# A change to a kernel

A Trainium2 kernel in Tile. Each change is traced through the code before it is run; then its result is given, and at the end why.

## The inputs

From the reference program:

~~~python
D_MODEL = 1024
BATCH = 1
SEQ = 1024
DEPTH = 1
MLA_HEADS = 8
MLA_Q_LORA = 256
MLA_KV_LORA = 128
MLA_NOPE = 64
MLA_ROPE = 32
MLA_V = 64
ROPE_THETA = 10000.0
Q_BLOCK = 128
GDN_HEADS = 4
GDN_DK = 128
GDN_DV = 128
GDN_CONV = 5
GDN_CHUNK = 64
D_FF = 4 * D_MODEL
EPS = 1e-6
MLA_WIDTH = MLA_HEADS * MLA_V
GDN_QK = GDN_HEADS * GDN_DK
GDN_WIDTH = GDN_HEADS * GDN_DV
GDN_QKV = 2 * GDN_QK + GDN_WIDTH
IN_SPLITS = (MLA_Q_LORA, MLA_KV_LORA, MLA_ROPE, GDN_QKV,
             GDN_HEADS, GDN_HEADS, GDN_HEADS, GDN_HEADS,
             GDN_WIDTH, D_MODEL, D_MODEL)
D_IN = (MLA_Q_LORA + MLA_KV_LORA + MLA_ROPE + GDN_QKV + 4 * GDN_HEADS
        + GDN_WIDTH + 2 * D_MODEL)
kernel_name = "hybrid_mla_gdn_gated_merge_encoder"
_drawn_inputs = setup_inputs
def setup_inputs(seed: int = 0) -> dict:
    key = jax.random.key(seed)
    ks = jax.random.split(key, 24)
    f32 = jnp.float32
    def nrm(k, shape, fan_in):
        return jax.random.normal(k, shape, f32) * (fan_in ** -0.5)
    def gain(k, shape):
        return 1.0 + 0.01 * jax.random.normal(k, shape, f32)
    x = jax.random.normal(ks[0], (BATCH, SEQ, D_MODEL), f32)
    offset = jax.random.randint(ks[1], (BATCH, 1), 0, 1024, dtype=jnp.int32)
    positions = (jnp.arange(SEQ, dtype=jnp.int32)[None, :] + offset).astype(jnp.int32)
    a_f = jax.random.uniform(ks[10], (DEPTH, GDN_HEADS), f32, 1.0, 16.0)
    a_b = jax.random.uniform(ks[11], (DEPTH, GDN_HEADS), f32, 1.0, 16.0)
    dt_f = jnp.exp(jax.random.uniform(ks[12], (DEPTH, GDN_HEADS), f32, math.log(1e-3), math.log(1e-1)))
    dt_b = jnp.exp(jax.random.uniform(ks[13], (DEPTH, GDN_HEADS), f32, math.log(1e-3), math.log(1e-1)))
    return {
        "x": x,
        "positions": positions,
        "norm1_w": gain(ks[2], (DEPTH, D_MODEL)),
        "w_in": nrm(ks[3], (DEPTH, D_MODEL, D_IN), D_MODEL),
        "q_norm_w": gain(ks[4], (DEPTH, MLA_Q_LORA)),
        "w_uq": nrm(ks[5], (DEPTH, MLA_Q_LORA, MLA_HEADS * (MLA_NOPE + MLA_ROPE)), MLA_Q_LORA),
        "kv_norm_w": gain(ks[6], (DEPTH, MLA_KV_LORA)),
        "w_ukv": nrm(ks[7], (DEPTH, MLA_KV_LORA, MLA_HEADS * (MLA_NOPE + MLA_V)), MLA_KV_LORA),
        "conv_w": nrm(ks[8], (DEPTH, GDN_CONV, GDN_QKV), GDN_CONV),
        "a_log_f": jnp.log(a_f),
        "dt_bias_f": dt_f + jnp.log(-jnp.expm1(-dt_f)),
        "a_log_b": jnp.log(a_b),
        "dt_bias_b": dt_b + jnp.log(-jnp.expm1(-dt_b)),
        "gdn_norm_w": gain(ks[9], (DEPTH, GDN_DV)),
        "w_proj_a": nrm(ks[14], (DEPTH, MLA_WIDTH, D_MODEL), MLA_WIDTH),
        "w_proj_b": nrm(ks[15], (DEPTH, GDN_WIDTH, D_MODEL), GDN_WIDTH),
        "w_out": nrm(ks[16], (DEPTH, D_MODEL, D_MODEL), D_MODEL),
        "norm2_w": gain(ks[17], (DEPTH, D_MODEL)),
        "w_ff1": nrm(ks[18], (DEPTH, D_MODEL, D_FF), D_MODEL),
        "w_ff2": nrm(ks[19], (DEPTH, D_FF, D_MODEL), D_FF),
        "final_norm_w": gain(ks[20], (D_MODEL,)),
    }
def setup_inputs(seed=0):
    import zlib
    import numpy as np
    out = dict(_drawn_inputs(seed))
    spreads = {}
    factors = {'norm1_w': 8.0,
     'q_norm_w': 29.255,
     'kv_norm_w': 32.392,
     'a_log_b': 4.549,
     'gdn_norm_w': 38.088,
     'norm2_w': 37.686,
     'final_norm_w': 35.236}
    for name, (base, spread) in spreads.items():
        noise = np.random.default_rng([zlib.crc32(name.encode()), seed]).standard_normal(out[name].shape)
        drawn = base * np.exp(spread * noise) if base else spread * noise
        out[name] = __import__('jax').numpy.asarray(drawn.astype(out[name].dtype))
    for name, factor in factors.items():
        out[name] = (out[name] * factor).astype(out[name].dtype)
    return out
~~~

## The kernel

This version passes the check below. Parts that the changes do not touch are left out, as marked.

~~~python
import math
from contextlib import ExitStack
import numpy as np
import concourse.bass as bass
import concourse.tile as tile
from concourse import mybir
from concourse._compat import with_exitstack
from concourse.masks import make_identity
F32 = mybir.dt.float32
F32R = mybir.dt.float32r
I32 = mybir.dt.int32
AF = mybir.ActivationFunctionType
ALU = mybir.AluOpType
AX = mybir.AxisListType
PSUM = bass.MemoryType.PSUM
DRAM = bass.MemoryType.DRAM
D = 1024
S = 1024
DFF = 4096
NH = 8
H = 4
C = 128
N = S // C
EPS = 1e-6
SCALE = 1.0 / math.sqrt(96.0)
GMIN = -120.0
MAGIC = 12582912.0
HALF = 512
ZAT = 8
NUNIT = 32
NFILL = 5
class Mem:
    def __init__(self, pool, tag, n):
        self.pool, self.tag, self.n = pool, tag, n
        self.live, self.k, self.peak = 0, 0, 0
    def alloc(self, r=False):
        self.live += 1
        self.k += 1
        self.peak = max(self.peak, self.live)
        assert self.live <= self.n, "no room"
        t = self.pool.tile([128, 1024], F32R if r else F32, tag=self.tag,
                           name=f"{self.tag}{self.k}", bufs=self.n)
        return Buf(self, t, r)
    def pair(self):
        return self.alloc(True), self.alloc(True)
class Buf:
    def __init__(self, mem, t, r):
        self.mem = mem
        self.r = t if r else None
        self.ap = t.bitcast(F32) if r else t
    def free(self):
        self.mem.live -= 1
def bc(ap, n):
    return ap.unsqueeze(2).to_broadcast([ap.shape[0], ap.shape[1], n])
def bcm(ap, n):
    return ap.unsqueeze(1).to_broadcast([ap.shape[0], n, ap.shape[1]])
@with_exitstack
def block_kernel(ctx: ExitStack, tc: tile.TileContext, xT, pos, cpar, gpar, w_in, w_uq, w_ukv,
                 w_proj, w_out, w_ff1, w_ff2, out, dbg=None):
    nc = tc.nc
    V, G, A, T = nc.vector, nc.gpsimd, nc.scalar, nc.tensor
    cp = ctx.enter_context(tc.tile_pool(name="cp", bufs=1))
    wp = ctx.enter_context(tc.tile_pool(name="wp", bufs=1))
    psA = ctx.enter_context(tc.tile_pool(name="psA", bufs=2, space=PSUM))
    psB = ctx.enter_context(tc.tile_pool(name="psB", bufs=4, space=PSUM))
    dr = ctx.enter_context(tc.tile_pool(name="dr", bufs=1, space=DRAM))
    def dump(name, ap):
        if dbg is not None and name in dbg:
            nc.sync.dma_start(dbg[name], ap)
    up = ctx.enter_context(tc.tile_pool(name="up", bufs=1))
    mem, fill = Mem(up, "u", NUNIT), Mem(up, "f", NFILL)
    bp = ctx.enter_context(tc.tile_pool(name="bp", bufs=1))
    sp = ctx.enter_context(tc.tile_pool(name="sp", bufs=1))
    def big(name):
        return bp.tile([128, 4096], F32, tag="b", name=name)
    def pa(name):
        return psA.tile([128, 1024], F32, tag="A", name=name)
    def pb(name):
        return psB.tile([128, 512], F32, tag="B", name=name)
    ident = cp.tile([128, 128], F32, name="ident")
    make_identity(nc, ident)
    ones = cp.tile([128, 128], F32, name="ones")
    V.memset(ones, 1.0)
    par = cp.tile([128, cpar.shape[1]], F32, name="par")
    nc.sync.dma_start(par, cpar)
    gp = cp.tile([64, 2], F32, name="gp")
    nc.sync.dma_start(gp, gpar)
    N1, N2, NF, QN, KVN, GN, CW, FREQ, PHI = 0, 8, 16, 24, 26, 27, 28, 88, 89
    def pcol(i):
        return par[:, i:i + 1]
    eps_t = cp.tile([128, 4], F32, name="eps_t")
    V.memset(eps_t[:, 0:1], EPS)
    V.memset(eps_t[:, 1:2], 128.0 * EPS * EPS)
    V.memset(eps_t[:, 2:3], 1.0)
    def wtile(src, name, eng=None):
        raw = wp.tile([128, 1024], F32, tag="wraw", name=f"{name}_r", bufs=3)
        nc.sync.dma_start(raw, src)
        hi = wp.tile([128, 1024], F32R, tag="whi", name=f"{name}_h", bufs=2)
        A.copy(hi, raw)
        lo = wp.tile([128, 1024], F32R, tag="wlo", name=f"{name}_l", bufs=2)
        (eng or V).tensor_tensor(lo, raw, hi.bitcast(F32), ALU.subtract)
        return hi, lo
    HS = [slice(0, HALF), slice(HALF, 2 * HALF)]
    def mm_pass(ps, w, x, start, stop):
        for sl in HS:
            T.matmul(ps[:, sl], w, x[:, sl], start=start, stop=stop)
    def mm3(ps, w, k0, xs):
        n = len(xs)
        for k, x in enumerate(xs):
            wk = w[0][:, (k0 + k) * 128:(k0 + k + 1) * 128]
            mm_pass(ps, wk, x[0].r, k == 0, False)
            mm_pass(ps, wk, x[1].r, False, False)
        for k, x in enumerate(xs):
            mm_pass(ps, w[1][:, (k0 + k) * 128:(k0 + k + 1) * 128], x[0].r, False, k == n - 1)
    def split(h, l, src, eng=V):
        A.copy(h.r, src)
        eng.tensor_tensor(l.r, src, h.ap, ALU.subtract)
    def sum_bc(tiles, name):
        ps = pa(name)
        for i, t in enumerate(tiles):
            for hf in range(2):
                T.matmul(ps[:, hf * HALF:(hf + 1) * HALF], ones, t[:, hf * HALF:(hf + 1) * HALF],
                         start=i == 0, stop=i == len(tiles) - 1)
        return ps
    nosync = mybir.DependencyInfo(mybir.DependencyClass.NoSync, mybir.DependencyReason.DATA)
    def rsqrt(dst, ps, scale, eps, m, t, after=None, eng=V):
        if after is not None:
            pre = A.preload_act_table_set("natural_log_exp_and_others")
            tc.add_manual_dep(pre.ins, after.ins.name, nosync, reason="table")
        ln = A.activation(dst, ps, AF.Ln, bias=eps, scale=scale)
        if after is not None:
            tc.add_manual_dep(ln.ins, pre.ins.name, nosync, reason="table")
        A.activation(dst, dst, AF.Exp, scale=-0.5)
        A.activation(t, dst, AF.Square)
        A.activation(m, ps, AF.Identity, bias=eps, scale=scale)
        eng.tensor_tensor(t, t, m, ALU.mult)
        eng.tensor_scalar(t, t, -0.5, 1.5, ALU.mult, ALU.add)
        eng.tensor_tensor(dst, dst, t, ALU.mult)
    cnt = [0]
    def half(name):
        cnt[0] += 1
        return sp.tile([128, 512], F32, tag="s", name=f"{name}{cnt[0]}", bufs=4)
    def rsqrt_bc(dst, ps, scale, eps, after=None, eng=V):
        for i, sl in enumerate(HS):
            rsqrt(dst.ap[:, sl], ps[:, sl], scale, eps, half("m"), half("t"),
                  None if i else after, eng)
    xt = []
    for k in range(8):
        xt.append(mem.alloc())
        nc.sync.dma_start(xt[k].ap, xT[k * 128:(k + 1) * 128, :])
    wz = [wtile(w_in[0], "wi0", G), wtile(w_in[1], "wi1", G)]
    psn = [pb("ps_n1a"), pb("ps_n1b")]
    acc = fill.alloc()
    for k in range(8):
        sq = acc if k == 0 else fill.alloc()
        last = A.activation(sq.ap, xt[k].ap, AF.Square)
        if 0 < k < 7:
            V.tensor_tensor(acc.ap, acc.ap, sq.ap, ALU.add)
            sq.free()
    for sl, ps in zip(HS, psn):
        T.matmul(ps, ones, acc.ap[:, sl], start=True, stop=False)
    for sl, ps in zip(HS, psn):
        T.matmul(ps, ones, sq.ap[:, sl], start=False, stop=True)
    acc.free()
    sq.free()
    r1 = fill.alloc()
    for i in range(2):
        rsqrt(r1.ap[:, HS[i]], psn[i], 1.0 / D, eps_t[:, 0:1], half("m"), half("t"),
              None if i else last)
    pz = [pa("ps_z0"), pa("ps_z1")]
    xs = []
    for k in range(8):
        x = xt[k].ap
        V.scalar_tensor_tensor(x, x, pcol(N1 + k), r1.ap, ALU.mult, ALU.mult)
        h, l = mem.pair()
        split(h, l, x, G if k % 2 else V)
        xt[k].free()
        xs.append((h, l))
        wk = slice(k * 128, (k + 1) * 128)
        for ps, w in zip(pz, wz):
            mm_pass(ps, w[0][:, wk], h.r, k == 0, False)
            mm_pass(ps, w[0][:, wk], l.r, False, False)
            mm_pass(ps, w[1][:, wk], h.r, False, k == 7)
    r1.free()
    wi = [0]
    def z_tile():
        i = wi[0]
        wi[0] += 1
        if i < 2:
            return pz[i]
        w = wtile(w_in[i], f"wi{i}", G)
        ps = pa(f"ps_z{i}")
        mm3(ps, w, 0, xs)
        return ps
    def conv_tile(dst, ch, slow=False):
        z = z_tile()
        if slow:
            zt = fill.alloc()
            A.copy(zt.ap, z)
            z = zt.ap
        c = CW + ch * 5
        A.activation(dst, z, AF.Copy, scale=pcol(c + 2))
        for t in (0, 1, 3, 4):
            o = t - 2
            d0, d1 = max(0, -o), S - max(0, o)
            V.scalar_tensor_tensor(dst[:, d0:d1], z[:, d0 + o:d1 + o], pcol(c + t),
                                   dst[:, d0:d1], ALU.mult, ALU.add)
        if slow:
            zt.free()
        A.activation(dst, dst, AF.Silu)
    kT = [mem.alloc() for _ in range(H)]
    kn = cp.tile([128, 32], F32, name="kn")
    d_ks = dr.tile([H, 128, 1024], F32, name="d_ks")
    d_vs = dr.tile([H, 128, 1024], F32, name="d_vs")
    def stack(src, h, dram):
        t = fill.alloc()
        for q in range(2):
            pst = pb(f"ps_st{h}_{q}")
            for n in range(4):
                o = (q * 4 + n) * C
                T.transpose(pst[:, n * C:(n + 1) * C], src.ap[:, o:o + C], ident)
            A.copy(t.ap[:, HS[q]], pst)
        A.dma_start(dram[h], t.ap)
        return t
    def k_tile(h, slow=False):
        conv_tile(kT[h].ap, 4 + h, slow)
        t = stack(kT[h], h, d_ks)
        for n in range(N):
            ins = A.activation(t.ap[:, n * C:(n + 1) * C], t.ap[:, n * C:(n + 1) * C], AF.Square,
                               accum_out=kn[:, h * N + n:h * N + n + 1])
        t.free()
        return ins
    for h in range(2):
        k_tile(h, True)
    ps = z_tile()
    zm = mem.alloc()
    A.copy(zm.ap, ps)
    d_misc = dr.tile([16, 1024], F32, name="d_misc")
    G.dma_start(d_misc, zm.ap[0:16, :])
    for h in range(2, H):
        last = k_tile(h)
    vl1, vl2 = mem.alloc(), mem.alloc()
    (i_gc, i_be, i_r, i_kd, i_cw, i_br, i_a, i_b, i_c, i_s0, i_s1, i_s2) = range(12)
    def L(i, p=slice(0, 64), c=slice(None)):
        t = vl1 if i < 8 else vl2
        return t.ap.rearrange("p (q c) -> p q c", q=8)[p, i % 8, c]
# ... lines 247 to 252 left out
    A.activation(tb, tb, AF.Exp, scale=-1.0)
# ... lines 254 to 263 left out
    sm = cp.tile([64, 4], F32, name="sm")
# ... lines 265 to 271 left out
    rk = cp.tile([128, 64], F32, name="rk")
    rt = cp.tile([128, 64], F32, name="rt")
# ... lines 274 to 281 left out
    A.activation(kd, gc, AF.Exp, scale=-1.0, bias=sm[:, 1:2])
# ... lines 283 to 290 left out
    st = cp.tile([128, 6, 64], F32, name="st")
    V.tensor_copy(st, psv[:, 0:384].rearrange("p (a b) -> p a b", a=6))
    V.tensor_scalar(st[:, i_gc, :], st[:, i_gc, :], -1.0, None, ALU.mult)
    dg = cp.tile([64, 64], F32, name="dg")
# ... lines 295 to 297 left out
    egl = cp.tile([128, 64], F32, name="egl")
# ... lines 299 to 305 left out
    d_vl = dr.tile([4, 64, 128], F32, name="d_vl")
    for q, i in enumerate((i_s0, i_s1, i_s2, i_gc)):
        G.dma_start(d_vl[q], L(i))
    sv = cp.tile([128, 3, 64], F32, name="sv")
# ... lines 310 to 312 left out
    d_rt = dr.tile([2, 128, 1024], F32, name="d_rt")
# ... lines 314 to 343 left out
    d_g = dr.tile([H, N, 2, 64, 64], F32, name="d_g")
    Gv = []
    for h in range(H):
        t = mem.alloc()
        for q in range(2):
            psg = pb(f"ps_g{h}_{q}")
            for n in range(4):
                kc = kT[h].ap[:, (q * 4 + n) * C:(q * 4 + n + 1) * C]
                T.matmul(psg[:, n * C:(n + 1) * C], kc, kc, start=True, stop=True)
            A.copy(t.ap[:, HS[q]], psg)
        Gv.append(t.ap.rearrange("p (n c) -> p n c", n=N))
        for f in range(2):
            G.dma_start(d_g[h, :, f].rearrange("n a b -> a n b"),
                        Gv[h][f * 64:(f + 1) * 64, :, f * 64:(f + 1) * 64])
    SY = big("SY")
# ... lines 359 to 361 left out
    for q in range(4):
        a0 = q * 16
        sdt = mem.alloc()
        sd, sy = sdt.ap.rearrange("p (a b) -> p a b", a=16), SYv[:, a0:a0 + 16, :]
        V.tensor_tensor(sd, bc(sv[:, 0, a0:a0 + 16], 64), bcm(sv[:, 0, :], 16), ALU.subtract)
        V.tensor_scalar(sd, sd, 0.0, None, ALU.min)
        A.activation(sd, sd, AF.Exp)
        V.tensor_tensor(sy, sy, sd, ALU.mult)
        V.tensor_tensor(sy, sy, bc(sv[:, 1, a0:a0 + 16], 64), ALU.mult)
        V.tensor_tensor(sy, sy, bcm(sv[:, 2, :], 16), ALU.mult)
        G.affine_select(out=sy, in_=sy, pattern=[[1, 16], [-1, 64]], base=a0, channel_multiplier=0,
                        compare_op=ALU.is_gt, fill=0.0)
        sdt.free()
    G.memset(SY[:, ::65], 1.0)
    dump("sy0", SY)
    krs = mem.alloc()
    d_kr = dr.tile([64, 1024], F32, name="d_kr")
    G.tensor_tensor(zm.ap[q64], zm.ap[q64], an, ALU.mult)
    A.copy(krs.ap[64:96, :], zm.ap[96:128, :])
    A.copy(krs.ap[96:128, :], zm.ap[64:96, :])
    G.tensor_tensor(krs.ap[q64], krs.ap[q64], zm.ap[q64], ALU.add)
    A.dma_start(d_kr, krs.ap[q64])
# ... lines 384 to 386 left out
    for h in range(H):
        conv_tile(vT[h].ap, 8 + h, slow=True)
    for h in range(H):
        stack(vT[h], h, d_vs).free()
    for t in vT:
        t.free()
    tp = mem.alloc()
    for j in range(1, 63):
        m = 63 - j
        t = tp.ap[:, 0:m * j].rearrange("p (a b) -> p a b", a=m)
        V.tensor_tensor(t, SYv[:, j + 1:64, j:j + 1].to_broadcast([128, m, j]),
                        SYv[:, j:j + 1, 0:j].to_broadcast([128, m, j]), ALU.mult)
        V.tensor_tensor(SYv[:, j + 1:64, 0:j], SYv[:, j + 1:64, 0:j], t, ALU.add)
    tp.free()
    dump("sy1", SY)
    d_x = dr.tile([128, 64, 64], F32, name="d_x")
    A.dma_start(d_x, SYv)
    d_z = dr.tile([20, 128, 1024], F32, name="d_z")
    ng = [0]
    def gate():
        i = ng[0]
        ng[0] += 1
        ps = z_tile()
        t = fill.alloc()
        A.activation(t.ap, ps, AF.Silu if i < 4 else AF.Sigmoid)
        A.dma_start(d_z[i], t.ap)
        t.free()
    d_q = dr.tile([NH, 128, 1024], F32, name="d_q")
    d_k = dr.tile([NH // 2, 128, 1024], F32, name="d_k")
    d_v = dr.tile([8, 128, 512], F32, name="d_v")
    def lora_norm(count, dim, wcol, name):
        tiles = []
        ps = None
        for i in range(count):
            pz_ = z_tile()
            t = fill.alloc()
            A.copy(t.ap, pz_)
            tiles.append(t)
        ps = pa(name)
        for i, t in enumerate(tiles):
            for sl in HS:
                sq = half("q")
                A.activation(sq, t.ap[:, sl], AF.Square)
                T.matmul(ps[:, sl], ones, sq, start=i == 0, stop=i == count - 1)
        r = fill.alloc()
        rsqrt_bc(r, ps, 1.0 / dim, eps_t[:, 0:1], eng=G)
        res = []
        for i, t in enumerate(tiles):
            G.tensor_scalar(t.ap, t.ap, pcol(wcol + i), 1.0, ALU.mult, ALU.mult)
            G.tensor_tensor(t.ap, t.ap, r.ap, ALU.mult)
            hh, ll = mem.pair()
            split(hh, ll, t.ap, G)
            t.free()
            res.append((hh, ll))
        r.free()
        return res
    cqn = lora_norm(2, 256, QN, "ps_cq")
    gate()
    gate()
    ckn = lora_norm(1, 128, KVN, "ps_ck")[0]
    tabs = [mem.alloc(), mem.alloc()]
    for i in range(2):
        nc.sync.dma_start(tabs[i].ap, d_rt[i])
    for h in range(NH):
        if h % 4 == 0:
            wq = wtile(w_uq[h // 4], f"wq{h}", G)
        psq = pa(f"ps_q{h}")
        mm3(psq, wq, (h % 4) * 2, cqn)
        t = fill.alloc()
        A.copy(t.ap, psq)
        G.tensor_tensor(t.ap, t.ap, tabs[h % 2].ap, ALU.mult)
        A.dma_start(d_q[h], t.ap)
        t.free()
        if h % 2:
            gate()
    wkv = wtile(w_ukv, "wkv", G)
    for h in range(NH // 2):
        psk = pa(f"ps_kk{h}")
        mm3(psk, wkv, h, [ckn])
        t = fill.alloc()
        A.copy(t.ap, psk)
        A.dma_start(d_k[h], t.ap)
        t.free()
    for kb in range(8):
        ks = slice(kb * 128, (kb + 1) * 128)
        psv = pb(f"ps_vv{kb}")
        for i, (a, b) in enumerate(((0, 0), (0, 1), (1, 0))):
            T.matmul(psv, ckn[a].r[:, ks], wkv[b][:, 512:1024], start=i == 0, stop=i == 2)
        t = half("v")
        A.copy(t, psv)
        A.dma_start(d_v[kb], t)
    for a, b in cqn + [ckn]:
# ... lines 479 to 482 left out
    while ng[0] < ZAT:
        gate()
    d_gc = d_vl[3]
    OFv = []
    for i in range(2):
# ... lines 488 to 490 left out
        for p0, b0, j0 in ((64, i * 16, 0), (0, 32 + i * 16, 64)):
            p = slice(p0, p0 + 64)
            A.dma_start(odv[p], d_gc[b0:b0 + 16, j0:j0 + 64].unsqueeze(0)
                              .to_broadcast([64, 16, 64]))
            V.tensor_tensor(odv[p], bc(st[p, i_gc, b0:b0 + 16], 64), odv[p], ALU.add)
            A.activation(odv[p], odv[p], AF.Exp, scale=-1.0)
            for e in range(2):
                V.tensor_tensor(ofv[p, e * 8:(e + 1) * 8], Gv[i * 2 + e][p, :, j0:j0 + 64],
                                odv[p, e * 8:(e + 1) * 8], ALU.mult)
            V.tensor_tensor(ofv[p], ofv[p], bc(st[p, i_br, b0:b0 + 16], 64), ALU.mult)
        OFv.append(ofv)
        od.free()
    for h in range(H):
# ... lines 504 to 506 left out
    ZF, ZB = [], []
    ZFb = big("ZF")
    def z_assemble(g):
        bs = slice(g * 8, (g + 1) * 8)
        zb = mem.alloc()
        ZF.append(ZFb[:, g * 1024:(g + 1) * 1024].rearrange("p (b c) -> p b c", b=8))
        ZB.append(zb.ap.rearrange("p (b c) -> p b c", b=8))
        zf, zb = ZF[g], ZB[g]
        xx, tx = fill.alloc(), fill.alloc()
        xf, x2_ = (xx.ap.rearrange("p (t b c) -> p t b c", t=2, b=8)[:, i] for i in range(2))
        tt = tx.ap.rearrange("p (t b c) -> p t b c", t=2, b=8)[:, 0]
# ... lines 518 to 523 left out
        of = OFv[g // 2][:, (g % 2) * 8:(g % 2 + 1) * 8]
        ptz, ptx = pb(f"ptz{g}"), pb(f"ptx{g}")
        for b in range(8):
            o = slice(b * 64, (b + 1) * 64)
            T.transpose(ptz[lo, o], xf[lo, b, :], ident[lo, lo])
            T.matmul(ptz[hi, o], xf[hi, b, :], ident[hi, hi], start=True, stop=True)
            T.matmul(ptx[hi, o], zb[hi, b, hi], ident[hi, hi], start=True, stop=True)
        pz3 = ptz.rearrange("p (b c) -> p b c", b=8)
        A.copy(zf[lo, :, lo], pz3[lo])
        V.tensor_copy(zf[hi, :, hi], pz3[hi])
        A.copy(x2_[hi], ptx.rearrange("p (b c) -> p b c", b=8)[hi])
        pt1 = pb(f"pt1{g}")
        for b in range(8):
            o = slice(b * 64, (b + 1) * 64)
            T.matmul(pt1[lo, o], of[hi, b, :], zf[hi, b, hi], start=True, stop=True)
            T.matmul(pt1[hi, o], of[lo, b, :], zb[lo, b, lo], start=True, stop=True)
        V.tensor_tensor(tt, pt1.rearrange("p (b c) -> p b c", b=8), bc(st[:, i_r, bs], 64), ALU.mult)
        pt2 = pb(f"pt2{g}")
        for b in range(8):
            o = slice(b * 64, (b + 1) * 64)
            T.matmul(pt2[lo, o], xf[lo, b, :], tt[lo, b, :], start=True, stop=True)
            T.matmul(pt2[hi, o], x2_[hi, b, :], tt[hi, b, :], start=True, stop=True)
        p23 = pt2.rearrange("p (b c) -> p b c", b=8)
        A.mul(zf[lo, :, hi], p23[lo], -1.0)
        A.mul(zb[hi, :, lo], p23[hi], -1.0)
        V.tensor_tensor(zf, zf, bc(st[:, i_be, bs], 128), ALU.mult)
        V.tensor_tensor(zb, zb, bc(st[:, i_be, 32 + g * 8:40 + g * 8], 128), ALU.mult)
        xx.free()
        tx.free()
    for g in range(4):
        z_assemble(g)
        gate()
    mem.live -= 2
    qT = [mem.alloc() for _ in range(H)]
    for h in range(H):
        conv_tile(qT[h].ap, h, slow=True)
    while ng[0] < 20:
        gate()
    for h, l in xs:
        h.free()
        l.free()
    KST, VST = [mem.alloc() for _ in range(H)], [mem.alloc() for _ in range(H)]
    for h in range(H):
        nc.sync.dma_start(VST[h].ap, d_vs[h])
        nc.sync.dma_start(KST[h].ap, d_ks[h])
    def nh(lst, n, h):
        return lst[h].ap[:, n * C:(n + 1) * C]
    KQ = []
    for n2 in range(N // 2):
        psq = pa(f"ps_kq{n2}")
        for n in (2 * n2, 2 * n2 + 1):
            cs = slice(n * C, (n + 1) * C)
            for h in range(H):
                o = (n % 2) * 512 + h * 128
                T.matmul(psq[:, o:o + 128], kT[h].ap[:, cs], qT[h].ap[:, cs], start=True, stop=True)
        t = mem.alloc()
        rcol = st[:, i_r, 0:32].rearrange("p (h n) -> p n h", h=H)[:, 2 * n2:2 * n2 + 2, :]
        V.tensor_tensor(t.ap.rearrange("p (n h c) -> p n h c", n=2, h=H),
                        psq.rearrange("p (n h c) -> p n h c", n=2, h=H),
                        rcol.unsqueeze(3).to_broadcast([128, 2, H, C]), ALU.mult)
        KQ.append(t)
    OT = [mem.alloc().ap for _ in range(H)]
    state = [None, None]
    hsl = [slice(h * 128, (h + 1) * 128) for h in range(H)]
    prep = {}
    def scan_prep(step, d):
        n = step if d == 0 else N - 1 - step
        cs = slice(n * C, (n + 1) * C)
        t0 = fill.alloc()
        ar, qs = t0.ap[:, 0:512], t0.ap[:, 512:1024]
        arv = ar.rearrange("p (h c) -> p h c", h=H)
        src = d_gc.rearrange("(d h n) c -> d n h c", d=2, h=H)[d, n]
        nc.sync.dma_start(arv, src.unsqueeze(0).to_broadcast([128, H, C]))
        if step:
            A.activation(qs, ar, AF.Exp)
            for h in range(H):
                G.tensor_tensor(qs[:, hsl[h]], qs[:, hsl[h]], qT[h].ap[:, cs], ALU.mult)
        sg = 1 if d == 0 else -1
        G.affine_select(out=arv, in_=arv, pattern=[[0, H], [sg, C]], base=0,
                        channel_multiplier=-sg, compare_op=ALU.is_ge, fill=-1e6)
        for h in range(H):
            c = d * 32 + h * N + n
            A.activation(ar[:, hsl[h]], ar[:, hsl[h]], AF.Exp, bias=st[:, i_gc, c:c + 1])
        V.tensor_tensor(ar, ar, KQ[n // 2].ap[:, (n % 2) * 512:(n % 2 + 1) * 512], ALU.mult)
        prep[step, d] = t0, ar, qs
    def st_k(c):
        step, d, n, cs, cols = c["key"]
        c["t1"] = mem.alloc()
        c["R"], c["vn"] = c["t1"].ap[:, 0:512], c["t1"].ap[:, 512:1024]
        if step:
            pk = pb(f"ps_k{d}_{n}")
            for h in range(H):
                T.matmul(pk[:, hsl[h]], kT[h].ap[:, cs], state[d][:, hsl[h]], start=True, stop=True)
            for h in range(H):
                V.scalar_tensor_tensor(c["R"][:, hsl[h]], pk[:, hsl[h]],
                                       st[:, i_cw, cols[h]:cols[h] + 1], nh(VST, n, h),
                                       ALU.mult, ALU.add)
    def st_v(c):
        step, d, n, cs, cols = c["key"]
        Zd = ZF if d == 0 else ZB
        pv = pb(f"ps_v{d}_{n}")
        for h in range(H):
            T.matmul(pv[:, hsl[h]], Zd[h][:, n, :], c["R"][:, hsl[h]] if step else nh(VST, n, h),
                     start=True, stop=True)
        if step < N - 1:
            V.tensor_tensor(c["R"].rearrange("p (h c) -> p h c", h=H),
                            pv.rearrange("p (h c) -> p h c", h=H),
                            bc(st[:, i_kd, cols[0]:cols[3] + 1:N], 128), ALU.mult)
        A.copy(c["vn"], pv)
    def st_s(c):
        step, d, n, cs, cols = c["key"]
        c["S"] = state[d]
        if step == N - 1:
            return
        pd = pb(f"ps_d{d}_{n}")
        for h in range(H):
            T.matmul(pd[:, hsl[h]], nh(KST, n, h), c["R"][:, hsl[h]], start=True, stop=True)
        Sn = half("S")
        if step:
            for h in range(H):
                V.scalar_tensor_tensor(Sn[:, hsl[h]], state[d][:, hsl[h]],
                                       egl[:, cols[h]:cols[h] + 1], pd[:, hsl[h]],
                                       ALU.mult, ALU.add)
        else:
            V.tensor_copy(Sn, pd)
        state[d] = Sn
    def st_o(c):
        step, d, n, cs, cols = c["key"]
        t0, ar, qs = prep.pop((step, d))
        po = pa(f"ps_o{d}_{n}")
        for h in range(H):
            if step:
                T.matmul(po[:, hsl[h]], c["S"][:, hsl[h]], qs[:, hsl[h]], start=True, stop=False)
            T.matmul(po[:, hsl[h]], c["vn"][:, hsl[h]], ar[:, hsl[h]], start=not step, stop=True)
        for h in range(H):
            if step < N // 2:
                A.copy(OT[h][:, cs], po[:, hsl[h]])
            else:
                V.tensor_tensor(OT[h][:, cs], OT[h][:, cs], po[:, hsl[h]], ALU.add)
        t0.free()
        c["t1"].free()
    qk = {}
    def load_head(h):
        odd = h % 2
        q, k = fill.alloc(), fill.alloc()
        nc.sync.dma_start(q.ap, d_q[h])
        nn, rp = slice(odd * 64, odd * 64 + 64), slice(64 - odd * 64, 128 - odd * 64)
        nc.sync.dma_start(k.ap[nn], d_k[h // 2, nn])
        nc.sync.dma_start(k.ap[rp], d_kr)
        qk[h] = mem.pair(), mem.pair()
        for x, (a, b) in zip((q, k), qk[h]):
            split(a, b, x.ap, G)
            x.free()
    Ps, PTs = {}, {}
    def attn_scores(h, qb):
        (qh, ql), (kh, kl) = qk[h]
        qsl = slice(qb * 128, (qb + 1) * 128)
        pss = pa(f"ps_s{h}_{qb}")
        for i, (a, b) in enumerate(((qh, kh), (qh, kl), (ql, kh))):
            for sl in HS:
                T.matmul(pss[:, sl], a.r[:, qsl], b.r[:, sl], start=i == 0, stop=i == 2)
        sx = sp.tile([128, 2], F32, tag="sx", name=f"sx{h}_{qb}", bufs=6)
        V.tensor_reduce(sx[:, 0:1], pss, AX.X, ALU.max, negate=True)
        P = mem.alloc()
        A.activation(P.ap, pss, AF.Exp, bias=sx[:, 0:1], accum_out=sx[:, 1:2])
        V.reciprocal(sx[:, 1:2], sx[:, 1:2])
        G.tensor_scalar(P.ap, P.ap, sx[:, 1:2], 1.0, ALU.mult, ALU.mult)
        Ps[h, qb] = P
        if qb == N - 1:
            for p in qk.pop(h):
                for t in p:
                    t.free()
    def attn_transpose(h, qb):
        qp, qq = divmod(qb, 2)
        if qq == 0:
            PTs[h, qp] = [mem.pair() for _ in range(2)]
        P = Ps.pop((h, qb))
        for kg in range(2):
            pt = pb(f"ps_pt{h}_{qb}_{kg}")
            for k in range(4):
                ko = (kg * 4 + k) * 128
                T.transpose(pt[:, k * 128:(k + 1) * 128], P.ap[:, ko:ko + 128], ident)
            p3 = pt.rearrange("p (k c) -> p k c", k=4)
            hh, ll = PTs[h, qp][kg]
            hv, hf_, lv = (x.rearrange("p (k c) -> p k c", k=4)[:, :, qq * 128:(qq + 1) * 128]
                           for x in (hh.r, hh.ap, ll.r))
            A.copy(hv, p3)
            V.tensor_tensor(lv, p3, hf_, ALU.subtract)
        P.free()
    def attn_out(h, qp):
        nope, rope = slice(0, 64), slice(64, 128)
        if h % 2:
            nope, rope = rope, nope
        PT = PTs.pop((h, qp))
        pso = pb(f"ps_pv{h}_{qp}")
        for kg in range(2):
            for k in range(4):
                kb = kg * 4 + k
                for i in range(2):
                    T.matmul(pso[:, 0:256], VC[kb].r[:, h * 128:(h + 1) * 128],
                             PT[kg][i].r[:, k * 256:(k + 1) * 256],
                             start=kb == 0 and i == 0, stop=kb == 7 and i == 1)
            for t in PT[kg]:
                t.free()
        tmp = sp.tile([128, 256], F32, tag="so", name=f"so{h}_{qp}", bufs=2)
        A.copy(tmp[nope], pso[rope, 0:256])
        V.tensor_tensor(OA[h // 2][nope, qp * 256:(qp + 1) * 256], pso[nope, 0:256],
                        tmp[nope], ALU.add)
    for d in range(2):
        scan_prep(0, d)
    for step in range(N):
        if step == N - 1:
            for t in KQ + KST:
                t.free()
            load_head(0)
        cc = []
        for d in range(2):
            n = step if d == 0 else N - 1 - step
            cc.append({"key": (step, d, n, slice(n * C, (n + 1) * C),
                               [d * 32 + h * N + n for h in range(H)])})
        for i, f in enumerate((st_k, st_v, st_s, st_o)):
            for c in cc:
                f(c)
            if i == 1 and step + 1 < N:
                for d in range(2):
                    scan_prep(step + 1, d)
    for t in VST + kT:
        t.free()
    mem.live -= 4
    d_s = dr.tile([H, 128, 1024], F32, name="d_s")
    for h in range(H):
        A.activation(qT[h].ap, qT[h].ap, AF.Square, scale=128.0 * math.sqrt(EPS))
        nc.sync.dma_start(d_s[h], qT[h].ap)
        qT[h].free()
    def delta_norm(h):
        o = OT[h]
        t1 = fill.alloc()
        nc.sync.dma_start(t1.ap, d_s[h])
        ps = pa(f"ps_on{h}")
        for sl in HS:
            sq = half("o")
            A.activation(sq, o[:, sl], AF.Square)
            T.matmul(ps[:, sl], ones, sq, start=True, stop=False)
            T.matmul(ps[:, sl], ones, t1.ap[:, sl], start=False, stop=True)
        r = fill.alloc()
        rsqrt_bc(r, ps, 1.0 / 128.0, eps_t[:, 1:2])
        V.scalar_tensor_tensor(o, o, pcol(GN), r.ap, ALU.mult, ALU.mult)
        nc.sync.dma_start(t1.ap, d_z[h])
        G.tensor_tensor(o, o, t1.ap, ALU.mult)
        t1.free()
        r.free()
    VC = []
    def load_v(kb):
        raw = half("v")
        nc.sync.dma_start(raw, d_v[kb])
        t = mem.alloc(True)
        VC.append(t)
        p4 = raw.rearrange("p (e t v) -> p e t v", t=2, v=64)
        v5 = t.r.rearrange("p (e t c) -> p e t c", t=2, c=128)
        f5 = t.ap.rearrange("p (e t c) -> p e t c", t=2, c=128)
        for t in range(2):
            hs, ls = (slice(0, 64), slice(64, 128)) if t == 0 else (slice(64, 128), slice(0, 64))
            A.copy(v5[:, :, t, hs], p4[:, :, t, :])
            G.tensor_tensor(v5[:, :, t, ls], p4[:, :, t, :], f5[:, :, t, hs], ALU.subtract)
    OAb = big("OA")
    OA = [OAb[:, i * 1024:(i + 1) * 1024] for i in range(4)]
    items = [(h, qb) for h in range(NH) for qb in range(N)]
    LEAD, LAG = 2, 1
    for i in range(-LEAD, len(items) + LAG):
        if 0 <= i + LEAD < len(items):
            h, qb = items[i + LEAD]
            attn_scores(h, qb)
            if qb == 4 and h + 1 < NH:
                load_head(h + 1)
        if i == -1:
            for kb in range(8):
                load_v(kb)
        if 0 <= i < len(items):
            attn_transpose(*items[i])
            if items[i][1] == 5 and items[i][0] % 2 == 0:
                delta_norm(items[i][0] // 2)
        if i >= LAG and items[i - LAG][1] % 2:
            h, qb = items[i - LAG]
            attn_out(h, qb // 2)
    for t in VC:
        t.free()
    oab = []
    for src in OA + OT:
        a, b = mem.pair()
        split(a, b, src)
        oab.append((a, b))
    mem.live -= 4
    mg = []
    for m in range(8):
        w = wtile(w_proj[m], f"wp{m}")
        sg = [fill.alloc(), fill.alloc()]
        for i in range(2):
            nc.sync.dma_start(sg[i].ap, d_z[4 + i * 8 + m])
        for i in range(2):
            ps = pa(f"ps_p{m}_{i}")
            mm3(ps, w, i * 4, oab[i * 4:i * 4 + 4])
            V.tensor_tensor(sg[i].ap, ps, sg[i].ap, ALU.mult)
        G.tensor_tensor(sg[0].ap, sg[0].ap, sg[1].ap, ALU.add)
        a, b = mem.pair()
        split(a, b, sg[0].ap)
        sg[0].free()
        sg[1].free()
        mg.append((a, b))
    for a, b in oab:
        a.free()
        b.free()
    YB = big("YB")
    Y = [YB[:, i * 1024:(i + 1) * 1024] for i in range(4)] + [fill.alloc().ap for _ in range(4)]
    x2 = []
    xsq = fill.alloc()
    for m in range(8):
        w = wtile(w_out[m], f"wo{m}")
        nc.sync.dma_start(Y[m], xT[m * 128:(m + 1) * 128, :])
        ps = pa(f"ps_w{m}")
        mm3(ps, w, 0, mg)
        V.tensor_tensor(Y[m], ps, Y[m], ALU.add)
        for hf in range(2):
            sl = slice(hf * HALF, (hf + 1) * HALF)
            if m == 0:
                A.activation(xsq.ap[:, sl], Y[m][:, sl], AF.Square)
            else:
                sq = half("q")
                A.activation(sq, Y[m][:, sl], AF.Square)
                G.tensor_tensor(xsq.ap[:, sl], xsq.ap[:, sl], sq, ALU.add)
        a, b = mem.pair()
        A.activation(a.r, Y[m], AF.Copy, scale=pcol(N2 + m))
        V.scalar_tensor_tensor(b.r, Y[m], pcol(N2 + m), a.ap, ALU.mult, ALU.subtract)
        x2.append((a, b))
    for a, b in mg:
        a.free()
# ... lines 859 to 861 left out
    ps = sum_bc([xsq.ap], "ps_n2")
    xsq.free()
    r2 = fill.alloc()
    rsqrt_bc(r2, ps, 1.0 / D, eps_t[:, 0:1])
    NG = 8
    us = {}
    def ff1(g):
        us[g] = []
        for i in range(4):
            f = g * 4 + i
            w = wtile(w_ff1[f], f"w1_{f}")
            ps = pa(f"ps_f{f}")
            mm3(ps, w, 0, x2)
            a, b = mem.pair()
            for hf in range(2):
                sl = slice(hf * HALF, (hf + 1) * HALF)
                t = half("t")
                V.scalar_tensor_tensor(t, ps[:, sl], 0.0, r2.ap[:, sl], ALU.max, ALU.mult)
                A.activation(a.r[:, sl], t, AF.Square)
                V.tensor_tensor(t, t, t, ALU.mult)
                V.tensor_tensor(b.r[:, sl], t, a.ap[:, sl], ALU.subtract)
            us[g].append((a, b))
    def ff2(g):
        for mp in range(4):
            w = wtile(w_ff2[g * 4 + mp], f"w2_{g}_{mp}")
            for mm in range(2):
                m = mp * 2 + mm
                ps = pa(f"ps_y{g}_{m}")
                mm3(ps, w, mm * 4, us[g])
                V.tensor_tensor(Y[m], ps, Y[m], ALU.add)
        for a, b in us[g]:
            a.free()
            b.free()
# ... lines 895 to 905 left out
        sq = xsq if m == 0 else mem.alloc()
# ... lines 907 to 917 left out
def _blocks(w, kt=8):
    k, m = w.shape
    return np.ascontiguousarray(w.reshape(k // 128, 128, m // 128, 128).transpose(2, 1, 0, 3)
                                .reshape(m // 128, 128, k))
def _layout(i):
# ... lines 923 to 936 left out
    cpar[64:128, 88] = np.tile(inv, 4)
# ... lines 938 to 971 left out
_ORDER = ["xT", "pos", "cpar", "gpar", "w_in", "w_uq", "w_ukv", "w_proj", "w_out", "w_ff1", "w_ff2"]
def kernel(**inputs):
    import concourse.bacc as bacc
    from concourse.bass_utils import run_bass_kernel_spmd
    arrays = _layout(inputs)
    nc = bacc.Bacc("TRN2", target_bir_lowering=False, num_devices=1)
    args = [nc.dram_tensor(n, arrays[n].shape, mybir.dt.from_np(arrays[n].dtype),
                           kind="ExternalInput").ap() for n in _ORDER]
    out = nc.dram_tensor("outT", (D, S), F32, kind="ExternalOutput").ap()
    with tile.TileContext(nc) as tc:
        block_kernel(tc, *args, out)
    r = run_bass_kernel_spmd(nc, [arrays], core_ids=[0])
    return np.ascontiguousarray(r.results[0]["outT"].T)[None]
~~~

## The check

Each version is built for the chip and then run in the instruction-level simulator with its race detector on. The run must end, and the outputs must be finite and agree with the reference within bounds. A version can fail by a data race, a semaphore race, a deadlock, NaN or inf, wrong values, a read of memory that it has not written, or a refusal by the build. The simulator fills memory that was never written with NaN and refuses most reads of bytes that still belong to an earlier tile. Tile gives a tile its slot at its first write; tiles of one tag take their slots in the order in which the code first writes them, while other ready work may be reordered; a deadlock over slots is found when the kernel is built. The race detector takes semaphore waits and drains, with what follows from them, as order. Queue order serves between TensorE's matmuls and transposes, except in the row-tile case below; on another engine it does not order a compute instruction's write after an earlier compute instruction's read, whatever the distance. It also counts as data races, when nothing orders them, two engines on one PSUM bank and 32-partition quadrant, reads included; two matmuls from different row tiles of one tiling mode into one bank and quadrant; and two Pool instructions in which different Q7 cores both read or both write the same 16 partitions, the cores being counted from each operand's start partition. A wait on an engine's compute instruction covers its earlier compute instructions. Most reads of SBUF or PSUM bytes last written under another tensor's name are refused, padding included.

## Change 1, to the kernel above

~~~diff
--- before.py
+++ after.py
@@ -29,6 +29,8 @@
 ZAT = 8
 NUNIT = 32
 NFILL = 5
+HQ = 1
+DQ = 5
 class Mem:
     def __init__(self, pool, tag, n):
         self.pool, self.tag, self.n = pool, tag, n
@@ -123,13 +125,15 @@
                          start=i == 0, stop=i == len(tiles) - 1)
         return ps
     nosync = mybir.DependencyInfo(mybir.DependencyClass.NoSync, mybir.DependencyReason.DATA)
+    def ln_exp_table(after):
+        pre = A.preload_act_table_set("natural_log_exp_and_others")
+        tc.add_manual_dep(pre.ins, after.ins.name, nosync, reason="table")
+        def before(ins):
+            tc.add_manual_dep(ins.ins, pre.ins.name, nosync, reason="table")
+        return before
     def rsqrt(dst, ps, scale, eps, m, t, after=None, eng=V):
-        if after is not None:
-            pre = A.preload_act_table_set("natural_log_exp_and_others")
-            tc.add_manual_dep(pre.ins, after.ins.name, nosync, reason="table")
-        ln = A.activation(dst, ps, AF.Ln, bias=eps, scale=scale)
-        if after is not None:
-            tc.add_manual_dep(ln.ins, pre.ins.name, nosync, reason="table")
+        before = ln_exp_table(after) if after is not None else lambda ins: None
+        before(A.activation(dst, ps, AF.Ln, bias=eps, scale=scale))
         A.activation(dst, dst, AF.Exp, scale=-0.5)
         A.activation(t, dst, AF.Square)
         A.activation(m, ps, AF.Identity, bias=eps, scale=scale)
@@ -408,9 +412,10 @@
         ng[0] += 1
         ps = z_tile()
         t = fill.alloc()
-        A.activation(t.ap, ps, AF.Silu if i < 4 else AF.Sigmoid)
+        ins = A.activation(t.ap, ps, AF.Silu if i < 4 else AF.Sigmoid)
         A.dma_start(d_z[i], t.ap)
         t.free()
+        return ins
     d_q = dr.tile([NH, 128, 1024], F32, name="d_q")
     d_k = dr.tile([NH // 2, 128, 1024], F32, name="d_k")
     d_v = dr.tile([8, 128, 512], F32, name="d_v")
@@ -426,10 +431,10 @@
         for i, t in enumerate(tiles):
             for sl in HS:
                 sq = half("q")
-                A.activation(sq, t.ap[:, sl], AF.Square)
+                last = A.activation(sq, t.ap[:, sl], AF.Square)
                 T.matmul(ps[:, sl], ones, sq, start=i == 0, stop=i == count - 1)
         r = fill.alloc()
-        rsqrt_bc(r, ps, 1.0 / dim, eps_t[:, 0:1], eng=G)
+        rsqrt_bc(r, ps, 1.0 / dim, eps_t[:, 0:1], last, G)
         res = []
         for i, t in enumerate(tiles):
             G.tensor_scalar(t.ap, t.ap, pcol(wcol + i), 1.0, ALU.mult, ALU.mult)
@@ -558,7 +563,7 @@
     for h in range(H):
         conv_tile(qT[h].ap, h, slow=True)
     while ng[0] < 20:
-        gate()
+        last = gate()
     for h, l in xs:
         h.free()
         l.free()
@@ -603,7 +608,9 @@
                         channel_multiplier=-sg, compare_op=ALU.is_ge, fill=-1e6)
         for h in range(H):
             c = d * 32 + h * N + n
-            A.activation(ar[:, hsl[h]], ar[:, hsl[h]], AF.Exp, bias=st[:, i_gc, c:c + 1])
+            ins = A.activation(ar[:, hsl[h]], ar[:, hsl[h]], AF.Exp, bias=st[:, i_gc, c:c + 1])
+            if step == 0:
+                before(ins)
         V.tensor_tensor(ar, ar, KQ[n // 2].ap[:, (n % 2) * 512:(n % 2 + 1) * 512], ALU.mult)
         prep[step, d] = t0, ar, qs
     def st_k(c):
@@ -671,8 +678,12 @@
         nc.sync.dma_start(k.ap[nn], d_k[h // 2, nn])
         nc.sync.dma_start(k.ap[rp], d_kr)
         qk[h] = mem.pair(), mem.pair()
+        yield
         for x, (a, b) in zip((q, k), qk[h]):
-            split(a, b, x.ap, G)
+            for sl in HS:
+                A.copy(a.r[:, sl], x.ap[:, sl])
+                G.tensor_tensor(b.r[:, sl], x.ap[:, sl], a.ap[:, sl], ALU.subtract)
+                yield
             x.free()
     Ps, PTs = {}, {}
     def attn_scores(h, qb):
@@ -729,13 +740,15 @@
         A.copy(tmp[nope], pso[rope, 0:256])
         V.tensor_tensor(OA[h // 2][nope, qp * 256:(qp + 1) * 256], pso[nope, 0:256],
                         tmp[nope], ALU.add)
+    before = ln_exp_table(last)
     for d in range(2):
         scan_prep(0, d)
     for step in range(N):
         if step == N - 1:
             for t in KQ + KST:
                 t.free()
-            load_head(0)
+            for _ in load_head(0):
+                pass
         cc = []
         for d in range(2):
             n = step if d == 0 else N - 1 - step
@@ -757,19 +770,22 @@
         qT[h].free()
     def delta_norm(h):
         o = OT[h]
-        t1 = fill.alloc()
+        t1, r = fill.alloc(), fill.alloc()
         nc.sync.dma_start(t1.ap, d_s[h])
-        ps = pa(f"ps_on{h}")
         for sl in HS:
+            ps = pb(f"ps_on{h}")
             sq = half("o")
             A.activation(sq, o[:, sl], AF.Square)
-            T.matmul(ps[:, sl], ones, sq, start=True, stop=False)
-            T.matmul(ps[:, sl], ones, t1.ap[:, sl], start=False, stop=True)
-        r = fill.alloc()
-        rsqrt_bc(r, ps, 1.0 / 128.0, eps_t[:, 1:2])
-        V.scalar_tensor_tensor(o, o, pcol(GN), r.ap, ALU.mult, ALU.mult)
+            T.matmul(ps, ones, sq, start=True, stop=False)
+            T.matmul(ps, ones, t1.ap[:, sl], start=False, stop=True)
+            yield
+            rsqrt(r.ap[:, sl], ps, 1.0 / 128.0, eps_t[:, 1:2], half("m"), half("t"))
+            yield
         nc.sync.dma_start(t1.ap, d_z[h])
-        G.tensor_tensor(o, o, t1.ap, ALU.mult)
+        for sl in HS:
+            V.scalar_tensor_tensor(o[:, sl], o[:, sl], pcol(GN), r.ap[:, sl], ALU.mult, ALU.mult)
+            G.tensor_tensor(o[:, sl], o[:, sl], t1.ap[:, sl], ALU.mult)
+            yield
         t1.free()
         r.free()
     VC = []
@@ -784,27 +800,37 @@
         for t in range(2):
             hs, ls = (slice(0, 64), slice(64, 128)) if t == 0 else (slice(64, 128), slice(0, 64))
             A.copy(v5[:, :, t, hs], p4[:, :, t, :])
-            G.tensor_tensor(v5[:, :, t, ls], p4[:, :, t, :], f5[:, :, t, hs], ALU.subtract)
+            V.tensor_tensor(v5[:, :, t, ls], p4[:, :, t, :], f5[:, :, t, hs], ALU.subtract)
     OAb = big("OA")
     OA = [OAb[:, i * 1024:(i + 1) * 1024] for i in range(4)]
     items = [(h, qb) for h in range(NH) for qb in range(N)]
     LEAD, LAG = 2, 1
+    heads, norms = [], []
     for i in range(-LEAD, len(items) + LAG):
         if 0 <= i + LEAD < len(items):
             h, qb = items[i + LEAD]
             attn_scores(h, qb)
-            if qb == 4 and h + 1 < NH:
-                load_head(h + 1)
+            if qb == HQ and h + 1 < NH:
+                heads.append(load_head(h + 1))
         if i == -1:
             for kb in range(8):
                 load_v(kb)
         if 0 <= i < len(items):
             attn_transpose(*items[i])
-            if items[i][1] == 5 and items[i][0] % 2 == 0:
-                delta_norm(items[i][0] // 2)
+            if items[i][1] == DQ and items[i][0] % 2 == 0:
+                norms.append(delta_norm(items[i][0] // 2))
         if i >= LAG and items[i - LAG][1] % 2:
             h, qb = items[i - LAG]
             attn_out(h, qb // 2)
+        for q in (heads, norms):
+            if q and next(q[0], q) is q:
+                q.pop(0)
+            elif q:
+                break
+    for q in norms:
+        for _ in q:
+            pass
+    assert not heads
     for t in VC:
         t.free()
     oab = []
~~~

### Trace

1. The hunks, in order.
- `HQ = 1`, `DQ = 5`: loop trigger points. `load_head` moves from qb 4 to qb 1.
- `ln_exp_table` is factored out of `rsqrt`. It adds NoSync edges on ScalarE only.
- `gate` returns its activation, and `lora_norm` passes its last Square as `after`.
- `last = gate()` and `before = ln_exp_table(last)`: the step-0 Exps of `scan_prep` follow one preload.
- `load_head` becomes a generator with its split in halves. It touches tags "f" and "u".
- `delta_norm` becomes a generator. `ps` moves from psA to psB (tag "B", bufs 4), `r` is allocated early, and it uses tags "s" and "f".
- `load_v`: the subtract moves from GpSimd to VectorE.
- Main loop: one generator step per trip, heads before norms.

2. Table edges. In `lora_norm`, `after` is the last Square, then the preload, then Ln of the first half. All point backwards in program order. `before` is assigned in `block_kernel` ahead of the first `scan_prep(0, d)` call, so the closure resolves. `ZAT` gives 8 gates and the z_assemble loop 4 more, so `while ng[0] < 20` runs and `last` is a real gate activation. No cycle arises. Parts of z_assemble are left out.

3. Generator driver. Item index is 8h+qb, and scores at trip i handle item i+2. `heads.append` for head h+1 fires at i = 8h−1. `load_head` has 1+4 yields, so `next` yields at trips 8h−1 … 8h+3, each time reaching `elif q: break`. At 8h+4 it is exhausted, popped, and norms gets a step on that same trip. Scores for head h+1 start at i = 8h+6. `qk[h+1]` is set at 8h−1 and fully written by 8h+3, so no early read occurs. Head 7 finishes at trip 52 and `assert not heads` holds.

4. Norm schedule. `delta_norm(0)` is appended at i = 5 and has 6 yields.
- Trip 5: matmuls for half 0. Trip 6: rsqrt half 0.
- Trips 7–11: head 2 loading holds the step.
- Trip 12: matmuls for half 1. Trip 13: rsqrt half 1. Trip 14: final half 0.
- Trips 15–19: head 3 loading.
- Trip 20: final half 1. Trip 21: exhausted and popped; norm 1, appended on that trip, takes no step.
- Norm 1 runs at 22 (matmuls), then 23–27 are heads, then 28 (rsqrt), 29, 30, then 36, 37, exhausted at 38.
- Norm 2 (appended 37) waits through 39–43, runs 44, 45, 46 (matmuls half 1), then 47–51 are heads, then 52 (rsqrt half 1).

So at trips 22 and 46 a PSUM tile is written, and its reader comes six trips later.

5. Does tag "B" deadlock while `ps_on1` is held from trip 22 to 28? Between them `attn_transpose` takes 2 tiles per trip and `attn_out` one every other trip, far more than 4. Slots come from a free pool at first write. With one held, three remain, and each `pt` and `pso` is released by readers in its own trip. The rsqrt at trip 28 needs only `ps`, `r` and two "s" tiles. With 2 of 4 "s" slots used, this closes on the slot count: PSUM does not block.

6. Tag "f", 5 slots. Counter first: a norm holds `t1, r` (2) and a head holds `q, k` (2), peak 4. Norms never overlap, since a generator allocates at its first `next`. The assert holds. First-write order for norm 1: `t1` at 22, `q`, `k` at 23, `r` at 28. At most 4 tiles are live and each is released by earlier code. Before trip −1, head 0's `q`, `k` and the prep tiles have all their readers emitted. No wait points forward.

7. Tag "u", 32 slots, which now carries the next head's 4 tiles from qb 1. What is live on entry? `xs`, `KQ`, `KST`, `VST`, `kT`, `qT` are freed. OT is 4 tiles, yet `mem.live -= 4` follows the scan. A second `mem.live -= 4` after `oab` is the one for OT. The first accounts for the four Gv tiles or another set; parts of lines 479–506 are left out. The earlier `-= 2` covers two more. The base count cannot be formed exactly.

The printed residents in attention are OT 4, VC 8, qk current 4, qk next 4, P up to 3, and PTs.
- PTs: `attn_transpose` at even qb allocates 4. `attn_out` for the earlier pair runs at i−1 odd, meaning trip i even, after the transpose. That gives 8 at that point.
- P: items i, i+1, i+2 are live after scores, so 3, freed at the end of the transpose.
- Total at an even trip: 4+8+8+3+8 = 31.

In the passing code `load_head(h+1)` ran at i = 8h+2 and `qk[h]` was freed at i = 8h+5. Even trips 8h+2 and 8h+4 therefore already saw both heads, 3 P and 8 PT. The new order adds trip 8h with the same 31. At h = 0, trip 0 has only 4 PT, and VC arrives at trip −1 after the head allocation. The peak is unchanged at 31 ≤ 32.

8. First-write order on "u". At trip 8h−1 the four pair tiles are created but unwritten. `qh`, `ql` are first written at 8h, and `kh`, `kl` at 8h+2. Slots are taken later than the counter assumes, so in trace order the occupancy is no higher than in step 7.

9. Split by halves. `A.copy(a.r[:, sl], …)` then `G.tensor_tensor(b.r[:, sl], x.ap[:, sl], a.ap[:, sl])`: all SBUF, 128 partitions from 0, both halves written. `k.ap[nn]` and `k.ap[rp]` cover all partitions. Consecutive Pool instructions start at partition 0, so each core keeps its own 16 partitions.

10. `delta_norm` data. `ps` is [128, 512], one bank, with `start=True` then accumulate, emitted together. ScalarE alone reads it (Ln, Identity). The name `ps_on{h}` repeats for the two halves; the fixed tag sets the slots, and each tile is written whole by its own matmuls before any read. Whether a repeated name is refused, the Trainium skill does not say; `wtile` and `half` keep names unique, while `ps_q{h}` style names do not repeat, so a small build risk stays open. The reload `dma_start(t1.ap, d_z[h])` comes after both halves' matmul reads in program order, a write-after-read that Tile tracks. The final ops per half match the old arithmetic. Norm 3 (appended 53) starts after norm 2 ends at 55 and runs 56–62; the drain loop precedes `oab` anyway.

11. "s" tag during attention: `sq` is read in its own step, and `m`, `t` likewise. `load_v` raw tiles are consumed at once. Nothing is held across a yield.

12. `load_v` on VectorE: both SBUF inputs start at partition 0, so the quadrant hang described in the Trainium skill's "VectorE: DVE Perf Modes" does not apply. VectorE writing an F32R view already occurs in `split`, and a 4-dimensional pattern in the KQ scaling, both legal forms for that engine.

13. Weighing. No certain fault was found. The riskiest new access is `ps_on1`, held across trips 23–27; it is closed by three free "B" slots and readers local to each trip. The repeated tile name is the remaining doubt. The forecast is a pass.

Verdict before the run: it passes the check (chance of passing: 77 in 100).

### Result

The version passed the check.

## Why change 1 passed

A near version read memory that it had not written, or went out of bounds:

~~~text
RuntimeError: Attempt to read data for sbuf tensor u157_5011 (id: 464) accessed memory that's potentially conflicting with
  - u152_4939 (line 43, id: 455)
~~~

From that version to this one:

~~~diff
--- before.py
+++ after.py
@@ -806,5 +806,5 @@
     items = [(h, qb) for h in range(NH) for qb in range(N)]
     LEAD, LAG = 2, 1
-    side = []
+    heads, norms = [], []
     for i in range(-LEAD, len(items) + LAG):
         if 0 <= i + LEAD < len(items):
@@ -812,5 +812,5 @@
             attn_scores(h, qb)
             if qb == HQ and h + 1 < NH:
-                side.append(load_head(h + 1))
+                heads.append(load_head(h + 1))
         if i == -1:
             for kb in range(8):
@@ -819,13 +819,17 @@
             attn_transpose(*items[i])
             if items[i][1] == DQ and items[i][0] % 2 == 0:
-                side.append(delta_norm(items[i][0] // 2))
+                norms.append(delta_norm(items[i][0] // 2))
         if i >= LAG and items[i - LAG][1] % 2:
             h, qb = items[i - LAG]
             attn_out(h, qb // 2)
-        if side and next(side[0], side) is side:
-            side.pop(0)
-            if side:
-                next(side[0])
-    assert not side
+        for q in (heads, norms):
+            if q and next(q[0], q) is q:
+                q.pop(0)
+            elif q:
+                break
+    for q in norms:
+        for _ in q:
+            pass
+    assert not heads
     for t in VC:
         t.free()
~~~

The weak point is `load_head`, now a generator: `qk[h]` is set before its first `yield`, but its four tiles are written only over the next four steps. Nothing makes `attn_scores` wait for a write that is emitted later, so the deciding rule comes from the code: all four steps must be emitted before the head's first scores.

The loop `for q in (heads, norms)` with `elif q: break` guarantees that. Head h+1 is appended at trip 8h−1, written at 8h to 8h+3, and first read at 8h+6.

The near version has one `side` queue. `delta_norm(0)` enters at trip 5 and yields at trips 5 to 10. `load_head(2)`, appended at trip 7, waits behind it and starts at trip 11. Its q halves are split at trips 12 and 13, its k halves at the ends of 14 and 15. `attn_scores(2, 0)` is emitted at the start of trip 14 and reads `kh` and `kl` before either has a write.

The message fits: a read of `u157_5011` hits bytes still owned by `u152_4939`, both of tag "u". `u157` is likely `kh`; the message does not say so. On a chip such scores would use an earlier tile's bytes as keys (not run).

The trace in hindsight. Two statements are false, and neither touches the verdict. Step 7 has VC arriving after the head allocation at trip −1; `heads.append` only creates the generator, so `load_v` allocates VC first and the head's tiles follow at the `next` that ends the trip. Step 10 says names of the `ps_q{h}` style do not repeat; `ps_st{h}_{q}` already repeats in the passing code, because `stack` is called for both `kT` and `vT`. Step 3 decided it: `qk[h+1]` is fully written by 8h+3 and first read at 8h+6. Step 13 ranked `ps_on1` as the riskiest access; the near run shows the head-load timing was the place that breaks.

The pass settles the doubt of step 10: the build accepts the repeated name `ps_on{h}`. It also settles step 5: holding a "B" slot over trips 23–27 gives no deadlock at build.

Step 7 guessed what the first `mem.live -= 4` covers, from left-out lines; its sum 4+8+8+3+8 = 31 recounts. Step 12 leaned on forms already in the passing code.

To carry over. When a producer becomes a generator stepped from a loop, count trips up to its last write and compare with the trip of the first read, including the trips it spends queued behind another generator.
